# A change to a kernel

A Trainium2 kernel in raw Bass. Each change is traced through the code before it is run; then its result is given, and at the end why.

## The inputs

From the reference program:

~~~python
D_MODEL = 1024
BATCH = 1
SEQ = 256
DEPTH = 2
N_A_LAYERS = DEPTH // 2
N_B_LAYERS = DEPTH - N_A_LAYERS
A_CHUNK = 128
A_GROUPS = 8
A_WIDTH = 2 * D_MODEL
A_GROUP_DIM = A_WIDTH // A_GROUPS
B_HEADS = 16
B_HEAD_DIM = D_MODEL // B_HEADS
B_BLOCK = 256
B_TOPK = 3
B_QCHUNK = 32
N_EXPERTS = 64
TOP_K = 8
N_GROUPS = 8
TOPK_GROUPS = 4
EXPERT_DIM = 256
SHARED_DIM = 256
ROUTED_SCALE = 2.5
MOE_ROW_BLOCK = 128
RMS_EPS = 1e-6
LN_EPS = 1e-5
NEG_INF = -1e30
POOL_GROUPS = 4
POOL_GROUP_DIM = 128
POOL_WIDTH = POOL_GROUPS * POOL_GROUP_DIM
POOL_WINDOWS = (2, 4, 8, 16)
LRU_HEADS = 10
LRU_HEAD_DIM = 128
LRU_WIDTH = LRU_HEADS * LRU_HEAD_DIM
CONV_WIDTH = 4
LRU_C = 8.0
D_FF = 2816
EPS = 1e-6
IN_WIDTH = POOL_WIDTH + 2 * LRU_WIDTH + 2 * D_MODEL
_drawn_inputs = setup_inputs
def setup_inputs(seed=0):
    out = dict(first_inputs(seed))
    for name, value in second_inputs(seed + 1).items():
        if name != "x":
            out[name + "_2"] = value
    return out
def setup_inputs(seed=0):
    import zlib
    import numpy as np
    out = dict(_drawn_inputs(seed))
    spreads = {}
    factors = {'norm_mix': 8.0,
     'norm_ffn': 2.809,
     'a_b_in': 8.0,
     'a_ln_g': 8.0,
     'a_ln_b': 8.0,
     'a_b_s': 8.0,
     'kv_norm': 8.0,
     'kv_ada_b': 8.0,
     'norm_ffn1_2': 4.689,
     'norm_mix_2': 3.841,
     'pool_b_2': 54.765,
     'conv_b_2': 3.251,
     'lru_b_a_2': 48.228,
     'lru_b_x_2': 24.067,
     'norm_ffn2_2': 5.632,
     'final_norm_2': 8.777}
    for name, (base, spread) in spreads.items():
        noise = np.random.default_rng([zlib.crc32(name.encode()), seed]).standard_normal(out[name].shape)
        drawn = base * np.exp(spread * noise) if base else spread * noise
        out[name] = __import__('jax').numpy.asarray(drawn.astype(out[name].dtype))
    for name, factor in factors.items():
        out[name] = (out[name] * factor).astype(out[name].dtype)
    return out
~~~

## The kernel

This version passes the check below. Parts that the changes do not touch are left out, as marked.

~~~python
from contextlib import ExitStack
import concourse.bass as bass
from concourse import mybir
from concourse.alu_op_type import AluOpType as ALU
ACT = mybir.ActivationFunctionType
AX = mybir.AxisListType
F32 = mybir.dt.float32
F32R = mybir.dt.float32r
BF16 = mybir.dt.bfloat16
I32 = mybir.dt.int32
D = 1024
S = 256
NE = 64
# ... lines 14 to 24 left out
class Mark:
    def __init__(self, sem, value):
        self.sem = sem
        self.value = value
def flat(marks):
    out = []
    for m in marks:
        if isinstance(m, Mark):
            out.append(m)
        elif m is not None:
            out += flat(m)
    return out
class Queue:
    def __init__(self, sem):
        self.sem = sem
        self.ops = []
        self.told = 0
        self.seen = {}
    def do(self, build, *after, tell=True):
        top = {}
        for m in flat(after):
            if self.seen.get(m.sem.name, 0) < m.value:
                self.seen[m.sem.name] = m.value
                top[m.sem.name] = m
        self.ops.append(("op", list(top.values()), build, self.sem if tell else None))
        if tell:
            self.told += 1
            return Mark(self.sem, self.told)
        return None
    def dma(self, sem, count, out, in_, *after):
        self.do(lambda e: e.dma_start(out, in_).then_inc(sem, 16), *after, tell=False)
        return Mark(sem, 16 * count)
    def blk(self, build, *waits, tell=None, note=False):
        self.ops.append(("op", list(waits), build, self.sem if note else tell))
        if note:
# ... lines 60 to 70 stand in the diff
        self.ops, inner = [], self.ops
        if otherwise:
            otherwise()
        self.ops, outer = keep, self.ops
        self.ops.append(("when", reg, value, inner, outer, less))
# ... lines 76 to 88 stand in the diff
                for w in op[1]:
                    if isinstance(w, Mark):
                        e.wait_ge(w.sem, w.value)
                    else:
                        e.wait_ge(w[0], self.r[w[1]])
# ... lines 94 to 121 stand in the diff
                if op[4]:
                    with e.Else():
                        self._replay(e, op[4])
def program(nc, I, out, upto=None, start=None):
    ctx = ExitStack()
    with ctx:
        _program(nc, ctx, I, out, upto, start)
def _program(nc, ctx, I, out, upto, start):
    def sb(name, shape, dt=F32):
        return ctx.enter_context(nc.sbuf_tensor("b_" + name, shape, dt))
    def sem(name):
        return ctx.enter_context(nc.semaphore("m_" + name))
    pe = Queue(sem("pe"))
    act = Queue(sem("act"))
    dve = Queue(sem("dve"))
    pool = Queue(sem("pool"))
    sp = Queue(sem("sp"))
    X = sb("x", [128, 8, S])
# ... lines 140 to 149 left out
    UH = sb("uh", [128, NA, 512], F32R)
    UL = sb("ul", [128, NA, 512], F32R)
    SA = sb("sa", [128, 2, 512])
    GG = sb("gg", [128, D])
    R = sb("r", [128, S])
# ... lines 155 to 166 left out
    SL = sb("sl", [128, 128])
    SLI = sb("sli", [128, 128], I32)
    IDB = sb("idb", [128, 128], BF16)
    M0 = sb("m0", [128, 1])
    C32 = sb("c32", [128, 4])
    ZR = sb("zr", [128, 1])
    TH = sb("th", [128, 8])
    SREP = sb("srep", [128, 8, 32])
    PICK = sb("pick", [128, 4])
    COL = sb("col", [128, 4, 128])
    AC = sb("ac", [128, 8, 8])
# ... lines 178 to 180 left out
    def bank(b):
        return PS[:, b, :]
    def f32(ap):
        return ap.bitcast(F32)
    def mm(o, l, r, start, stop, *after, tell=False):
        return pe.do(lambda e: e.matmul(o, l, r, start=start, stop=stop, skip_group_check=True),
                     *after, tell=tell)
    def transpose(o, i, *after, tell=False, start=True):
        k = i.shape[0]
        return pe.do(lambda e: e.matmul(o, i, IDN[0:k, 0:k], start=start, stop=True, is_transpose=True,
                                        skip_group_check=True), *after, tell=tell)
    def a_fn(o, i, fn, *after, bias=0.0, scale=1.0, accum=None):
        return act.do(lambda e: e.activation(o, i, fn, bias=bias, scale=scale, accum_out=accum)
                      if accum is not None else e.activation(o, i, fn, bias=bias, scale=scale), *after)
    def v_tt(o, a, b, op, *after):
        return dve.do(lambda e: e.tensor_tensor(o, a, b, op), *after)
    def v_ts(o, a, s1, s2, op0, op1, *after):
        return dve.do(lambda e: e.tensor_scalar(o, a, s1, s2, op0, op1), *after)
    def v_t1(o, a, s1, op0, *after):
        return dve.do(lambda e: e.tensor_scalar(o, a, s1, None, op0), *after)
    def v_stt(o, a, s, b, op0, op1, *after):
        return dve.do(lambda e: e.scalar_tensor_tensor(o, a, s, b, op0, op1), *after)
    def v_cs(o, a, b, init, *after):
        return dve.do(lambda e: e.tensor_tensor_scan(o, a, b, init, ALU.mult, ALU.add), *after)
    def v_cp(o, a, *after):
        return dve.do(lambda e: e.tensor_copy(o, a), *after)
    bank_free = [[] for _ in range(8)]
    sm_in = {}
    def load_small(q, name, o, i, *after):
        if name not in sm_in:
            sm_in[name] = [sem("in_" + name), 0]
        s = sm_in[name]
        s[1] += 1
        return q.dma(s[0], s[1], o, i, *after)
# ... lines 215 to 231 left out
    for s, names in enumerate(stacks):
# ... lines 233 to 265 left out
    k_sl = v_cp(SL[:], SLI[:], k_sli)
    k_idb = v_cp(IDB[:], IDN[:], k_idn)
    a = dve.do(lambda e: e.memset(C32[:, 0:2], -32.0))
    k_c32 = dve.do(lambda e: e.memset(C32[:, 2:4], 0.0))
    k_zr = dve.do(lambda e: e.memset(ZR[:], 0.0))
# ... lines 271 to 274 left out
    m = a_fn(SCOL, bank(7)[:, 0:8], ACT.Silu, m)
    bank_free[7] = [m]
    k_sc = v_cp(SREP[:], SCOL.unsqueeze(2).to_broadcast([128, 8, 32]), m)
# ... lines 278 to 283 left out
        bank_free[b] = [c]
# ... lines 285 to 294 left out
    class Stream:
        def __init__(self):
# ... lines 297 to 310 left out
            self.sems = [sem(f"ring{i}") for i in range(NX)]
        def load(self):
            while len(self.tiles) < len(plan):
                kind, src, j = plan[len(self.tiles)]
                pos = self.pos
                if self.held is not None:
                    pos, self.held = self.held, None
                elif kind == "gate":
                    pos = 3 * self.turn[self.expert % 5 if self.expert < NE - 1 else 0]
                    self.expert += 1
                elif kind == "router":
                    pos = (pos + 2) // 3 * 3
                if pos >= (NX if kind in ("gate", "up", "down") else NLOW):
                    pos = 0
                if kind == "router":
                    self.expert, self.turn = 0, [1, 2, 0, 3, 4] if pos == 0 else [2, 0, 1, 3, 4]
                    kind = "split"
                old = self.last.get(pos)
                if old is not None and old not in self.freed:
                    return self.again(pos)
                gate = [] if pos < NLOW else self.mid if pos < NMID else self.high[pos - NMID] if pos < NX - 1 \
                    else self.spare
                if gate is None:
                    return self.again(pos)
                t = Tile()
                t.kind, t.slot = kind, pos
                t.n, t.h, t.j = len(self.tiles), [], j
                t.size = src.shape[1] * src.shape[2]
                t.space = MEM[:, 2048 * pos:]
                if pos == NX - 1:
                    t.space = MEM[:, 2048 * NMID:]
                elif pos >= NMID:
                    t.space = WT[:, 2048 * (pos - NMID):]
                t.ring = t.space[:, 0:t.size]
                self.count[pos] += 1
                t.here = sp.dma(self.sems[pos], self.count[pos], t.ring.rearrange("p (j f) -> p j f", j=j), src,
                                self.freed.get(old), gate)
                self.last[pos] = t.n
                self.pos = pos + 1
                self.tiles.append(t)
        def again(self, pos):
            self.held = pos
        def split(self):
            end = self.halves + self.burst
            while self.at < len(self.tiles) and self.at <= self.taken + self.look and self.halves < end:
# ... lines 356 to 367 left out
                ml = q.do((lambda l, src, h: lambda e: e.tensor_tensor(l, src, f32(h), ALU.subtract))(l, src, h),
# ... lines 369 to 393 left out
    def up(t, b, ready, tokens=False, hs=None, halves=(0, 1)):
        o = bank(b)
        xh, xl = hs or (HH, HL)
        for k in halves:
            first = k == 0
            h, l, mh, ml, _ = t.h[k]
            h3 = h.rearrange("p (j f) -> p j f", j=4)
            l3 = l.rearrange("p (j f) -> p j f", j=4)
            for w3, mw, rs in ((h3, mh, (xh, xl)), (l3, ml, (xh,))):
                for j in range(4):
                    for c in range(2):
                        for r in rs:
                            end = w3 is l3 and j == 3 and c == 1
                            half = slice(128 * c, 128 * (c + 1))
# ... lines 408 to 414 left out
    def down(t, banks, uh, ul, ready, first, last):
        parts = []
        for k in range(2):
            h, l, mh, ml, _ = t.h[k]
# ... lines 419 to 498 left out
        bank_free[b] = [v]
# ... lines 500 to 516 left out
        bank_free[b] = [st["r"]]
# ... lines 518 to 533 left out
    def modulated(a_cols, b_cols, ready, hs=None, free=None, low=(dve, dve)):
        xh, xl = hs or (HH, HL)
        free = free if hs else hfree[0]
# ... lines 537 to 569 left out
        def f(c):
            b = base + c // 2
            k = factor if isinstance(factor, float) else factor[:, c:c + 1]
            x = X[:, c, :]
            m = v_stt(x, bank(b)[:, 256 * (c % 2):256 * (c % 2) + 256], k, x, ALU.mult, ALU.add,
                      marks[c], st["x"][c], st["xr"][c], ready)
            if c % 2:
                bank_free[b] = [m]
            st["x"][c], st["xr"][c] = [m], []
# ... lines 579 to 584 left out
    class Ada:
# ... lines 586 to 588 left out
        def step(self):
            j = self.j
            self.j += 1
            if j == 0:
                ada_end()
            t = W.take("raw")
            for g in range(4):
                m = mm(bank(2)[32 * g:32 * (g + 1), :], SREP[:, j, :], t.ring[:, 512 * g:512 * (g + 1)],
                       j == 0, j == 7, t.here, k_sc, bank_free[2] if j == 0 else None, tell=g == 3)
            W.done_raw(t, m)
            if j == 7:
                r = v_cp(ROW, bank(2), m, row_free[0])
                bank_free[2] = [r]
                def rest():
                    for i in range(4):
                        m = mm(bank(3)[:, 4 * i:4 * i + 4], ROW[:, 128 * i:128 * (i + 1)], PICK[:], i == 0, True,
                               r, k_pick, bank_free[3] if i == 0 else None, tell=i == 3)
                    row_free[0] = [m]
                    self.then(m)
                ada_rest.append(rest)
    def to_cols(m, half, o, bias, norm=None, extra=None):
# ... lines 610 to 612 left out
        bank_free[3] = [v]
        return v if norm is None else v_stt(o, o, 1.0, norm, ALU.add, ALU.mult, v, col_m)
    A1, B1, A2, B2, A3, B3, G1, G2 = [AC[:, i, :] for i in range(8)]
# ... lines 616 to 619 left out
        def f(m):
            ac["b1"] = to_cols(m, 0, B1, ada_b(i, 0), extra=ac.get("read1"))
            ac["a1"] = to_cols(m, 1, A1, ada_b(i, 1), cols("norm_mix", 8 * i, 8), extra=ac.get("read1"))
        return f
    def then_g1(i):
        def f(m):
            ac["g1"] = to_cols(m, 0, G1, ada_b(i, 2), extra=ac.get("g1_read"))
            ac["b2"] = to_cols(m, 1, B2, ada_b(i, 3), extra=ac.get("read2"))
        return f
    def then_g2(i):
        def f(m):
            ac["a2"] = to_cols(m, 0, A2, ada_b(i, 4), cols("norm_ffn", 8 * i, 8), extra=ac.get("read2"))
            ac["g2"] = to_cols(m, 1, G2, ada_b(i, 5), extra=ac.get("g2_read"))
# ... lines 633 to 650 left out
    def gmlp():
# ... lines 652 to 669 left out
        def emit():
# ... lines 671 to 721 left out
            for kind, x in seq:
# ... lines 723 to 730 left out
                if i < 8:
# ... lines 732 to 735 left out
                    v = v_tt(vi, pair(bank(b)), BV[i // 4][:, 256 * (i % 4):256 * (i % 4) + 256].unsqueeze(1)
                             .to_broadcast([128, 2, 256]), ALU.add, m, bv)
# ... lines 738 to 751 left out
                elif i < 16:
# ... lines 753 to 755 left out
                    m = up(t, b, hm)
# ... lines 757 to 761 left out
                    if i < 12:
                        tt, n = (i - 8) // 2, (i - 8) % 2
                        vn.append(v_ts(V[:, tt, 1024 * n:1024 * (n + 1)], V[:, tt, 1024 * n:1024 * (n + 1)],
                                       MV[:, tt, 0:1], MV[:, tt, 1:2], ALU.subtract, ALU.mult, sq))
# ... lines 766 to 780 left out
        def spatial(g, V, UT, T1, T2, WT, vn, ut, k12):
# ... lines 782 to 790 left out
            for k in range(2):
# ... lines 792 to 797 left out
                p = v_stt(z.rearrange("p (a b) -> p a b", a=2),
                          bank(b)[:, 256 * k:256 * (k + 1)].rearrange("p (a b) -> p a b", a=2),
                          col("ln_g", c), w.unsqueeze(1).to_broadcast([128, 2, 128]), ALU.mult, ALU.add, m, q)
# ... lines 801 to 806 left out
    def swiglu_plan(groups):
# ... lines 808 to 814 left out
        for _, _, s in seq:
            plan.append(s)
        return seq
    def swiglu(seq, n, hm, factors, after=None):
        u = {}
        held = []
        def evacuate(kind, i, m):
            w = SA[:, i % 2, :]
            b = 2 * (i % 2) + (kind == "b")
            if kind == "a":
                v = v_tt(pair(w), pair(bank(b)), two(R[:]), ALU.mult, m, st["r"], sa_free[i % 2])
                bank_free[b] = [v]
                g = a_fn(w, w, ACT.Silu, v)
# ... lines 828 to 836 left out
        for kind, i, _ in seq:
            t = W.take("split")
            if kind == "d":
# ... lines 840 to 842 left out
                if i == 1 and after:
                    after()
                continue
            m = up(t, 2 * (i % 2) + (kind == "b"), hm)
# ... lines 847 to 855 left out
    def moe(l):
# ... lines 857 to 859 left out
        for e in range(NE):
            plan.append(("gate", I["moe_w_gate"][l, e].rearrange("(j p) f -> p j f", p=128), 8))
            plan.append(("up", I["moe_w_up"][l, e].rearrange("(j p) f -> p j f", p=128), 8))
# ... lines 863 to 865 left out
        def area(n):
            at[0] += n
            return MC[:, at[0] - n:at[0]]
        X3 = [area(1024).bitcast(BF16).rearrange("p (t d) -> p t d", t=2) for _ in range(3)]
        D1 = area(768)
        LG = D1[:, 0:256]
        GT = D1[:, 256:384].rearrange("p (t g k) -> p t g k", t=2, g=8)
        GE = D1[:, 384:512].rearrange("p (t g k) -> p t g k", t=2, g=8)
        M8 = D1[:, 512:640].rearrange("p (g k) -> p g k", k=8)
        TRI = D1[:, 640:704].rearrange("p (g k) -> p g k", g=8)
        ON8 = D1[:, 704:768]
        CT = D1[:, 256:704]
        SCO = area(128).rearrange("p (t e) -> p t e", t=2)
        CHF = area(128)
        CH = CHF.rearrange("p (t e) -> p t e", t=2)
        BI = area(64)
        GS = area(16).rearrange("p (t g) -> p t g", t=2)
        RK = area(16).rearrange("p (t g) -> p t g", t=2)
        GM = area(16).rearrange("p (t g) -> p t g", t=2)
        V8 = area(16).rearrange("p (t k) -> p t k", t=2)
        MR = area(128).rearrange("p (t e) -> p t e", t=2)
        WT2 = area(128).rearrange("p (t e) -> p t e", t=2)
        WD = area(128).rearrange("p (t e) -> p t e", t=2)
        W3 = area(192).bitcast(BF16).rearrange("p (t e c) -> p t e c", t=2, c=3)
        RNK = area(130).rearrange("p (t e) -> p t e", t=2)
# ... lines 891 to 897 stand in the diff
        XT = area(256)
        SG = area(64)
        HK = area(64)
        HT = area(64)
        PP = area(128).bitcast(BF16).rearrange("p (t s) -> p t s", t=2)
        PG = area(64).bitcast(BF16).rearrange("p (t s) -> p t s", t=2)
        assert at[0] <= MS - 256
        OH = UH[:, 0:2, :].rearrange("p a b -> p (a b)")
        OL = UL[:, 0:2, :].rearrange("p a b -> p (a b)")
        PTS = UH[:, 2, 0:256]
        XR = MEM[:, 2048 * NMID:2048 * NMID + 2048].rearrange("p (t d) -> p t d", t=2)
        sems = {k: sem(f"{k}_{l}") for k in ("PT", "C", "G", "Dd", "F", "E", "aS", "aT", "aP", "aH0", "aH1", "aH2", "aH3",
                                             "vP", "vQ", "vW", "vH", "vM", "vX", "vL", "vR", "W", "PG")}
        sPT, sC, sG, sD, sF, sE, aS, aT, aP, aH0, aH1, aH2, aH3, vP, vQ, vW, vH, vM, vX, vL, vR, sW, sPG = sems.values()
        aH = [aH0, aH1, aH2, aH3]
        def logits(hm):
            t = W.take("split")
            first = True
            for k in range(2):
                h, lo, mh, ml, _ = t.h[k]
                h3 = h.rearrange("p (j f) -> p j f", j=4)
                l3 = lo.rearrange("p (j f) -> p j f", j=4)
                for w3, mw, rs in ((h3, mh, (HH, HL)), (l3, ml, (HH,))):
                    for j in range(4):
                        for r in rs:
                            end = w3 is l3 and j == 3
# ... lines 924 to 928 left out
        def constants():
# ... lines 930 to 933 left out
            return tri, pool.do(lambda e: e.tensor_copy(PTS, ZR[:].to_broadcast([128, 256])), k_zr, flat(ufree))
        def route(m, bi, tri, zero, xp):
            free = st["scr"]
            c = v_cp(LG[0:64, :], bank(7)[0:64, 0:256], m, free)
            next(xp)
# ... lines 939 to 941 left out
            s = a_fn(SCO, bank(7)[:, 0:128].rearrange("p (t e) -> p t e", t=2), ACT.Sigmoid, m, free)
            bank_free[7] = [s]
            ch = v_tt(CH, SCO, BI.unsqueeze(1).to_broadcast([128, 2, 64]), ALU.add, s, bi)
            for g in range(16):
                m = dve.do((lambda g: lambda e: e.max(M8[:, g, :], CHF[:, 8 * g:8 * g + 8]))(g), ch)
            gs = v_tt(GS.rearrange("p t g -> p (t g)").unsqueeze(2), M8[:, :, 0:1], M8[:, :, 1:2], ALU.add, m)
            mine = GS.unsqueeze(3).to_broadcast([128, 2, 8, 8])
            other = GS.unsqueeze(2).to_broadcast([128, 2, 8, 8])
            a = v_tt(GT, other, mine, ALU.is_gt, gs)
            b = v_tt(GE, other, mine, ALU.is_equal, gs)
            c = v_tt(GE, GE, TRI.unsqueeze(1).to_broadcast([128, 2, 8, 8]), ALU.mult, b, tri)
# ... lines 953 to 955 left out
            n = v_ts(RK, GM, 1.0, 1e30, ALU.subtract, ALU.mult, g)
            gm = GM.rearrange("p t g -> p (t g)").unsqueeze(2).to_broadcast([128, 16, 8])
            rk = RK.rearrange("p t g -> p (t g)").unsqueeze(2).to_broadcast([128, 16, 8])
# ... lines 959 to 966 left out
            for c in range(8):
                mm(bank(c // 2)[:, 256 * (c % 2):256 * (c % 2) + 256], OH[:, 128 * c:128 * (c + 1)], PTS, c % 2 == 0,
# ... lines 969 to 979 left out
            r0 = dve.do(lambda e: e.memset(RNK[:, :, NE:NE + 1], -1000.0), free)
            r = v_stt(RNK[:, :, 0:NE], bank(7)[:, 128:256].rearrange("p (t e) -> p t e", t=2), 1000.0, MR, ALU.add, ALU.mult,
                      m, q)
            r = v_t1(RNK[:, :, 0:NE], RNK[:, :, 0:NE], -1000.0, ALU.add, r)
            c = v_tt(CT[0:1, :].rearrange("p (e i) -> p e i", i=7),
                     bank(7)[0:1, 256:320].unsqueeze(2).to_broadcast([1, 64, 7]),
                     TH[0:1, 0:7].unsqueeze(1).to_broadcast([1, 64, 7]), ALU.is_gt, m, d, x2, k_th)
            bank_free[7] = [c]
            c = dve.do(lambda e: e.tensor_reduce(NBF[0:1, 0:NE], CT[0:1, :].rearrange("p (e i) -> p e i", i=7), AX.X,
                                                 ALU.add), c)
            c = dve.do(lambda e: e.tensor_reduce(NBF[0:1, NE:NE + 1], NBF[0:1, 0:NE], AX.X, ALU.add), c)
            c = v_t1(NBF[0:1, NE:NE + 1], NBF[0:1, NE:NE + 1], NE - 1.0, ALU.add, c)
            nb = v_cp(NBX[0:1, 0:NE + 1], NBF[0:1, 0:NE + 1], c)
            w1 = v_cp(W3[:, :, :, 0:1], WT2.unsqueeze(3), w)
            w2 = v_tt(WD, WT2, W3[:, :, :, 0:1].rearrange("p t e c -> p t (e c)"), ALU.subtract, w1)
            w3 = v_cp(W3[:, :, :, 1:2], WD.unsqueeze(3), w2)
            w4 = v_tt(W3[:, :, :, 2:3], WD.unsqueeze(3), W3[:, :, :, 1:2], ALU.subtract, w3)
            yield [r, r0], nb, [w4]
        def x_parts(tm, rc):
            free = st["scr"]
            d = []
            parts = []
            for t in range(2):
                for n in range(2):
                    f = slice(512 * n, 512 * (n + 1))
                    src, r = bank(2 * t + n), RC[:, t:t + 1]
                    a = a_fn(X3[0][:, t, f], src, ACT.Copy, tm[2 * t + n], rc, free, scale=r)
                    parts.append((t, n, f, src, r, a))
            yield
            for t, n, f, src, r, a in parts:
                m = a_fn(XR[:, t, f], src, ACT.Copy, free, scale=r)
                bank_free[2 * t + n] = [m]
                d.append(m)
            d = [pool.do((lambda t: lambda e: e.tensor_tensor(XR[:, t, :], XR[:, t, :], X3[0][:, t, :],
                                                              ALU.subtract))(t), d[2 * t + 1], a) for t in range(2)]
            st["rc_free"] = st["rc_free"] + [m]
            yield
            s = []
            for t in range(2):
                a = a_fn(X3[1][:, t, :], XR[:, t, :], ACT.Copy, d[t])
                s.append(pool.do((lambda t: lambda e: e.tensor_tensor(X3[2][:, t, :], XR[:, t, :], X3[1][:, t, :],
                                                                      ALU.subtract))(t), a))
            yield s
        def blocks(rank, nb, w3, xp, z, between, shared):
            def gather(after):
                for j in range(8):
                    for tt in range(2):
                        for c in range(3):
                            i = 3 * tt + c
                            pe.blk((lambda j, tt, c, i: lambda e: e.matmul(
# ... lines 1030 to 1043 stand in the diff
                for k in range(2):
                    for c in range(4):
                        end = k == 1 and c == 3
                        pe.blk((lambda k, c: lambda en: en.matmul(
# ... lines 1048 to 1054 stand in the diff
                marks = []
                for j in range(8):
                    for c in range(4):
                        once = j == 0 and c == 0
                        end = j == 7 and c == 3
                        m = pe.blk((lambda j, c: lambda en: en.matmul(
# ... lines 1061 to 1112 stand in the diff
                                                                     CUR[:, tt:tt + 1], None, ALU.is_equal))(tt),
                             *((k_sl, *after) if tt == 0 else ()), tell=vP if tt else None)
            def pool_body(e, last):
                def part(half):
                    def f():
# ... lines 1118 to 1226 stand in the diff
            W.split()
            tri, z = constants()
            tm = [None] * 4
            table(ACT.Sqrt)
            for c in range(8):
                st["res"](c)
                squares_fast(c)
                for t in range(2):
                    b = 2 * t + c // 4
                    tm[b] = transpose(bank(b)[:, 128 * (c % 4):128 * (c % 4) + 128], X[:, c, 128 * t:128 * (t + 1)],
                                      st["x"][c], bank_free[b] if c % 4 == 0 else None, tell=True)
                st["xr"][c] = st["xr"][c] + [tm[b]]
            W.burst, W.relieve = 2, (0, 1)
            W.split()
            W.burst = 99
            rstd(4)
            rc = st["rc"]
            table(ACT.Sigmoid)
            xp = x_parts(tm, rc)
            next(xp)
            hm = modulated(A2, B2, [ac["a2"], ac["b2"]], low=(dve, pool))
            ac["read2"] = flat(hm)
            lm = logits(hm)
            W.split()
            routed = route(lm, bi, tri, z, xp)
            next(routed)
            table(ACT.Silu)
            xp = next(xp)
            W.spare = xp
            w = SA[:, 0, :]
            t = W.take("split")
            a = up(t, 4, hm)
            W.relieve = ()
            first = [half[4] for half in t.h]
            t = W.take("split")
            W.lend(*first)
            g = a_fn(w, bank(4), ACT.Silu, a, sa_free[0])
            bank_free[4] = [g]
            rank, nb, w3 = next(routed)
            up(t, 6, hm, halves=(0,))
            p = []
            def between():
                b = up(t, 6, hm, halves=(1,))
                W.lend(*[i for i in range(NH) if W.high[i] is None])
# ... lines 1271 to 1274 left out
            def shared(k):
                if k == 0:
                    down.append(W.take("raw"))
                for c in range(8):
                    x = mm(bank(c // 2)[:, 256 * (c % 2):256 * (c % 2) + 256],
                           down[0].ring[:, 1024 * k + 128 * c:1024 * k + 128 * (c + 1)],
                           w[:, 256 * k:256 * (k + 1)], False, False, down[0].here, p, tell=c == 7)
# ... lines 1282 to 1284 left out
            m, fin, ym = blocks(rank, nb, w3, xp, z, between, shared)
            for i in range(4, 8):
                bank_free[i] = [m, *fin]
            W.hfree = [flat([W.freed[W.last[p]] for p in range(NMID, NX) if p in W.last])] * NH
# ... lines 1289 to 1291 left out
            st["scr"] = [m, *fin, ym[7]]
# ... lines 1293 to 1295 left out
    def attention():
# ... lines 1297 to 1314 left out
        def emit():
            free = st["scr"]
            row_free[0] = flat([row_free[0], free])
# ... lines 1318 to 1324 left out
            ac["g2_read"] = flat(st["x"])
            for _ in range(2):
                adakv.step()
            rstd(4)
            hm = modulated(A1, B1, [ac["a1"], ac["b1"]])
            ac["read1"] = flat(hm)
            for _ in range(2):
                adakv.step()
            evq, evk = [], []
            for i in range(4):
# ... lines 1335 to 1337 left out
                m = up(t, b, hm)
                e = v_cp(QT[:, 2 * i:2 * i + 2, :], pair(bank(b)), m, free)
                bank_free[b] = [e]
                evq.append(e)
                if i < 2:
                    adakv.step()
                    adakv.step()
                if i == 2:
                    ada_end()
                    h2 = modulated(A3, B3, [ac["a3"], ac["b3"]], (H2, L2), free)
                    ac["read3"] = flat(h2)
            hfree[0] = [m]
            for i in range(8):
                t = W.take("split")
                b = 4 + i % 2
                if i < 4:
                    m = up(t, b, h2, hs=(H2, L2))
                    e = v_cp(KT[:, 2 * i:2 * i + 2, :], pair(bank(b)), m, free)
                else:
                    m = up(t, b, h2, tokens=True, hs=(H2, L2))
                    f = 256 * (i - 4)
                    e = v_cp(VV[:, :, f:f + 256], bank(b).rearrange("p (t f) -> p t f", t=2), m, free)
                bank_free[b] = [e]
                evk.append(e)
                if i >= 3:
                    fill[i - 3][0].step()
            hlast = m
            pfree = [[free], [free]]
            tfree = [[free], [free]]
            om = {}
            def scores(h):
                r = slice(64 * (h % 2), 64 * (h % 2) + 64)
# ... lines 1370 to 1404 left out
            def values(h, e, y):
# ... lines 1406 to 1410 left out
                o0, o1 = o[:, 64 * k:64 * k + 64], o[:, 256 + 64 * k:256 + 64 * k + 64]
# ... lines 1412 to 1466 left out
    def store(gain):
        o = sem("out")
# ... lines 1469 to 1502 left out
    def twice(norm, gain):
# ... lines 1504 to 1509 left out
        free = st["scr"]
# ... lines 1511 to 1568 left out
    def ffn(l, gain, wu, wd, norm=None):
        groups = [((wu, i), (wu, NG + i), (wd, i)) for i in range(NG)]
        seq = swiglu_plan(groups)
        def emit():
# ... lines 1573 to 1576 left out
            else:
# ... lines 1578 to 1580 left out
                hm, factors, after = twice(norm, cols(gain, 8 * l, 8))
# ... lines 1582 to 1584 left out
    def hybrid(l):
# ... lines 1586 to 1596 left out
        for _, _, s in seq:
# ... lines 1598 to 1606 left out
        def emit():
            free = st.get("scr")
# ... lines 1609 to 1899 left out
    with nc.Block() as block:
        @block.tensor
        def _(e):
            pe.replay(e)
        @block.scalar
        def _(e):
            act.replay(e)
        @block.vector
        def _(e):
            dve.replay(e)
        @block.gpsimd
        def _(e):
            pool.replay(e)
        @block.sync
        def _(e):
# ... lines 1915 to 1939 left out
~~~

## The check

Each version is built for the chip and then run in the instruction-level simulator with its race detector on. The run must end, and the outputs must be finite and agree with the reference within bounds. A version can fail by a data race, a semaphore race, a deadlock, NaN or inf, wrong values, a read of memory that it has not written, or a refusal by the build. The simulator fills memory that was never written with NaN and refuses most reads of bytes that still belong to an earlier tile.

## Change 1, to the kernel above

~~~diff
--- before.py
+++ after.py
@@ -60,11 +60,13 @@
             self.told += 1
             return Mark(self.sem, self.told)
         return None
-    def loop(self, count, body):
+    def fetch(self, count):
+        self.ops.append(("fetch", count))
+    def loop(self, body):
         self.ops, keep = [], self.ops
         body()
         self.ops, inner = keep, self.ops
-        self.ops.append(("loop", count, inner))
+        self.ops.append(("loop", inner))
     def when(self, reg, value, body, otherwise=None, less=False):
         self.ops, keep = [], self.ops
         body()
@@ -76,13 +78,20 @@
     def one_of_four(self, reg, body):
         self.when(reg, 2, lambda: self.when(reg, 0, body(0), body(1)),
                   lambda: self.when(reg, 2, body(2), body(3)), less=True)
-    def step(self):
-        self.ops.append(("step",))
-    def restart(self):
-        self.ops.append(("restart",))
+    def set(self, **values):
+        for name, value in values.items():
+            self.ops.append(("set", name, value))
+    def add(self, name, value=1):
+        self.ops.append(("add", name, value))
+    def mask(self, to, name, bits):
+        self.ops.append(("mask", to, name, bits))
     def replay(self, e):
-        self.r = None
+        self.r = {}
         self._replay(e, self.ops)
+    def _reg(self, e, name):
+        if name not in self.r:
+            self.r[name] = e.alloc_register(f"{self.sem.name}_{name}")
+        return self.r[name]
     def _replay(self, e, ops):
         for op in ops:
             if op[0] == "op":
@@ -94,28 +103,19 @@
                 ins = op[2](e)
                 if op[3] is not None:
                     ins.then_inc(op[3], 1)
-            elif op[0] == "restart":
-                if self.r is None:
-                    self.r = {k: e.alloc_register(f"{self.sem.name}_{k}")
-                              for k in ("n0", "n1", "n2", "n3", "q1", "o1", "g", "p1", "p2", "k")}
-                for k, v in (("n0", 0), ("n1", 1), ("n2", 2), ("n3", 3), ("q1", 3), ("o1", 1), ("g", 1),
-                             ("p1", 1), ("p2", 2)):
-                    e.reg_mov(self.r[k], v)
-            elif op[0] == "step":
-                r = self.r
-                e.reg_alu(r["q1"], r["n0"], 3, ALU.bitwise_and)
-                e.reg_alu(r["o1"], r["n0"], 1, ALU.bitwise_and)
-                for k in ("n0", "n1", "n2", "n3"):
-                    e.reg_add(r[k], r[k], 1)
-                e.reg_alu(r["p1"], r["n3"], 1, ALU.logical_shift_right)
-                e.reg_add(r["p2"], r["p1"], 1)
-                e.reg_add(r["g"], r["n1"], 2)
-                e.reg_alu(r["g"], r["g"], 2, ALU.logical_shift_right)
+            elif op[0] == "set":
+                self._reg(e, op[1])
+                e.reg_mov(self.r[op[1]], op[2])
+            elif op[0] == "add":
+                e.reg_add(self.r[op[1]], self.r[op[1]], op[2])
+            elif op[0] == "mask":
+                e.reg_alu(self._reg(e, op[1]), self.r[op[2]], op[3], ALU.bitwise_and)
+            elif op[0] == "fetch":
+                e.load(self._reg(e, "k"), op[1])
             elif op[0] == "loop":
-                e.load(self.r["k"], op[1])
                 with e.If_ne(self.r["k"], 0):
                     with e.Fori(0, self.r["k"]):
-                        self._replay(e, op[2])
+                        self._replay(e, op[1])
             else:
                 with (e.If_lt if op[5] else e.If_eq)(self.r[op[1]], op[2]):
                     self._replay(e, op[3])
@@ -891,7 +891,7 @@
         SW = area(2)
         CUR = area(2)
         WS = area(2)
-        JK = area(20)
+        JK = area(32)
         NBF = area(66)
         NBX = area(66).bitcast(I32)
         XM = area(512).rearrange("p (j h s) -> p j h s", j=8, h=2)
@@ -1030,14 +1030,14 @@
                                 bank(5)[:, 64 * j:64 * j + 64], X3[c][:, tt, 128 * j:128 * (j + 1)],
                                 PG[:, tt, :], start=i == 0, stop=i == 5, skip_group_check=True))(j, tt, c, i),
                                 *(after if i == 0 and j == 0 else ()), tell=sG if i == 5 and j == 7 else None)
-            def combine(k1, note=False):
+            def combine(note=False):
                 marks = []
                 for c in range(8):
                     for k, o in enumerate((OH, OL)):
                         marks.append(pe.blk((lambda c, o, k: lambda e: e.matmul(
                             bank(c // 2)[:, 256 * (c % 2):256 * (c % 2) + 256], o[:, 128 * c:128 * (c + 1)], PTS,
                             start=False, stop=k == 1, skip_group_check=True))(c, o, k),
-                            *(((vL, k1), (aP, k1)) if c == 0 and k == 0 else ()),
+                            *(((vL, "n2"),) if c == 0 and k == 0 else ()),
                             tell=sF if c == 7 and k == 1 else None, note=note and c % 2 == 1 and k == 1))
                 return [marks[4 * (c // 2) + 3] for c in range(8)]
             def down_block(td):
@@ -1048,7 +1048,7 @@
                             bank(7)[32 * c:32 * c + 32, 0:256], HT[:, 32 * k:32 * k + 32],
                             td.ring[:, 1024 * k + 256 * c:1024 * k + 256 * c + 256], start=k == 0, stop=k == 1,
                             skip_group_check=True))(k, c),
-                            *((td.here, (aT, "n1"), (vL, "n1")) if k == 0 and c == 0 else ()),
+                            *((td.here, (aT, "n2"), (vL, "n2")) if k == 0 and c == 0 else ()),
                             tell=sE if end else None)
             def pe_body(e, tg, td, first):
                 gu = tg.space[:, 0:4096].rearrange("p (a k) -> p a k", a=2)
@@ -1061,52 +1061,59 @@
                             bank(4)[32 * c:32 * c + 32, 0:128].rearrange("p (a f) -> p a f", a=2),
                             XT[:, 32 * j:32 * j + 32], gu[:, :, 256 * j + 64 * c:256 * j + 64 * c + 64],
                             start=j == 0, stop=j == 7, skip_group_check=True))(j, c),
-                            *((tg.here, tg.up.here, (vX, "n1")) if once else ()),
+                            *((tg.here, tg.up.here, (vX, "n2")) if once else ()),
                             tell=sC if end else None, note=once and first)
                         marks.append(m)
                 for tt in range(2):
                     pe.blk((lambda tt: lambda en: en.matmul(
                         bank(6)[:, 64:67], PP[:, tt, :], W3[:, tt, e, :], start=tt == 0, stop=tt == 1,
-                        skip_group_check=True))(tt), *(((vQ, "n2"), (aT, "n1")) if tt == 0 else ()),
+                        skip_group_check=True))(tt), *(((vQ, "n2"), (aT, "n2")) if tt == 0 else ()),
                         tell=sW if tt == 1 else None)
-                pe.when("o1", 0, lambda: gather(((vP, "n3"),)))
                 if td is not None:
-                    pe.when("q1", 0, lambda: combine("n1"))
+                    def odd():
+                        pe.add("n3", 2)
+                        gather(((vP, "n3"),))
+                        pe.when("q", 3, combine)
+                    pe.when("o", 1, odd)
                     down_block(td)
                 for k in range(2):
                     pe.blk((lambda k: lambda en: en.matmul(
                         bank(6)[64 * k:64 * k + 64, 0:64], HK, IDN[:].rearrange("p (a k s) -> p a k s", a=2, k=2)[:, :, k, :],
                         start=True, stop=True, skip_group_check=True))(k),
-                        *(((vH, "n1"),) if k == 0 else ()), tell=sD if k == 1 else None)
+                        *(((vH, "n2"),) if k == 0 else ()), tell=sD if k == 1 else None)
                 for tt in range(2):
                     m = pe.blk((lambda tt: lambda en: en.matmul(
                         bank(4)[:, 128 + 128 * tt:256 + 128 * tt], PP[:, tt, :], IDB[:], start=True, stop=True,
                         skip_group_check=True))(tt), *(((aP, "n2"),) if tt == 0 else ()),
                         tell=sPT if tt == 1 else None, note=tt == 0 and first)
                     marks.append(m)
-                pe.step()
+                pe.add("n2")
+                pe.mask("q", "n2", 3)
+                pe.mask("o", "n2", 1)
                 return marks
-            def act_stack(w):
+            def act_stack(*w):
                 def variant(q):
                     def f():
                         p = slice(32 * q, 32 * q + 32)
                         if q == 0:
                             act.blk(lambda en: en.activation(PTS, bank(4)[:, 128:384], ACT.Copy, scale=M0[:]),
-                                    w, (sF, "g"), tell=aP)
+                                    *w, (sF, "g"), tell=aP)
+                            act.add("g")
                         else:
-                            act.blk(lambda en: en.activation(PTS[p, :], bank(4)[p, 128:384], ACT.Copy), w, tell=aP)
+                            act.blk(lambda en: en.activation(PTS[p, :], bank(4)[p, 128:384], ACT.Copy), *w, tell=aP)
                         for c in range(4):
                             act.blk((lambda c: lambda en: en.activation(
                                 OH[p, 256 * c:256 * c + 256], bank(7)[32 * c:32 * c + 32, 0:256], ACT.Copy))(c),
-                                *(((sE, "n1"),) if c == 0 else ()), tell=aH[c])
+                                *(((sE, "n2"),) if c == 0 else ()), tell=aH[c])
                     return f
-                act.one_of_four("q1", variant)
+                act.one_of_four("q", lambda v: variant((v + 1) % 4))
             def act_body(first):
-                act.blk(lambda en: en.activation(SG, bank(4)[:, 0:64], ACT.Silu), (sC, "n1"), tell=aS)
+                act.blk(lambda en: en.activation(SG, bank(4)[:, 0:64], ACT.Silu), (sC, "n2"), tell=aS)
                 if not first:
-                    act_stack((vH, "n1"))
-                act.blk(lambda en: en.activation(HT, bank(6)[:, 0:64], ACT.Copy), (sD, "n1"), tell=aT)
-                act.step()
+                    act_stack((vH, "n2"))
+                act.blk(lambda en: en.activation(HT, bank(6)[:, 0:64], ACT.Copy), (sD, "n2"), tell=aT)
+                act.add("n2")
+                act.mask("q", "n2", 3)
             def pick(half, *after):
                 for tt in range(2):
                     pool.blk((lambda tt: lambda en: en.tensor_scalar(PG[:, tt, 32 * half:32 * half + 32], SL[:, 0:32],
@@ -1118,109 +1125,126 @@
                         pg = PG[:, :, 32 * half:32 * half + 32].unsqueeze(2).to_broadcast([128, 2, 4, 32])
                         pool.blk(lambda en: en.tensor_tensor(PP.rearrange("p t (c s) -> p t c s", c=4), pg, pg,
                                                              ALU.mult), (vP, "n1"), (sPT, "n1"), tell=vQ)
+                        if half == 0:
+                            pool.add("g")
                         if last:
                             pool.blk(lambda en: en.tensor_tensor(CUR.unsqueeze(2), RNK[:, :, e + 1:e + 2],
-                                                                 C32[:, 2:4].unsqueeze(2), ALU.add), (sG, "p1"),
+                                                                 C32[:, 2:4].unsqueeze(2), ALU.add), (sG, "g"),
                                      tell=vR)
                         else:
-                            pool.blk(lambda en: en.tensor_tensor(CUR, CUR, C32[:, 0:2], ALU.add), (sG, "p1"), tell=vR)
-                        pick(half, (vR, "n2"), (vQ, "n1"))
+                            pool.blk(lambda en: en.tensor_tensor(CUR, CUR, C32[:, 0:2], ALU.add), (sG, "g"), tell=vR)
+                        pick(half, (vR, "n1"), (vQ, "n1"))
                     return f
-                pool.when("o1", 0, part(0), part(1))
-                pool.step()
-            def inputs(half, k, *after):
-                if half == 0:
-                    a = A2.unsqueeze(2).to_broadcast([128, 8, 64])
-                    dve.blk(lambda en: en.tensor_tensor(XM.rearrange("p j h s -> p j (h s)"),
-                                                        bank(5).rearrange("p (j s) -> p j s", j=8), a, ALU.mult),
-                            (sG, k), tell=vM)
+                pool.when("o", 0, part(0), part(1))
+                pool.add("n1")
+                pool.mask("o", "n1", 1)
+            def gathered():
+                a = A2.unsqueeze(2).to_broadcast([128, 8, 64])
+                dve.blk(lambda en: en.tensor_tensor(XM.rearrange("p j h s -> p j (h s)"),
+                                                    bank(5).rearrange("p (j s) -> p j s", j=8), a, ALU.mult),
+                        (sG, "g"), tell=vM)
+            def inputs(half, *after):
                 b = B2.unsqueeze(2).to_broadcast([128, 8, 32])
                 dve.blk(lambda en: en.tensor_tensor(XT.rearrange("p (j s) -> p j s", j=8), XM[:, :, half, :], b,
-                                                    ALU.add), (vM, "p1"), *after, tell=vX)
-            def dve_stack():
-                def variant(q):
-                    def f():
-                        p = slice(32 * q, 32 * q + 32)
-                        for c in range(4):
-                            dve.blk((lambda c: lambda en: en.tensor_tensor(
-                                OL[p, 256 * c:256 * c + 256], bank(7)[32 * c:32 * c + 32, 0:256],
-                                f32(OH[p, 256 * c:256 * c + 256]), ALU.subtract))(c),
-                                (aH[c], "n1"), tell=vL if c == 3 else None)
-                    return f
-                dve.one_of_four("q1", variant)
+                                                    ALU.add), *after, tell=vX)
+            def dve_stack(q):
+                p = slice(32 * q, 32 * q + 32)
+                for c in range(4):
+                    dve.blk((lambda c: lambda en: en.tensor_tensor(
+                        OL[p, 256 * c:256 * c + 256], bank(7)[32 * c:32 * c + 32, 0:256],
+                        f32(OH[p, 256 * c:256 * c + 256]), ALU.subtract))(c),
+                        (aH[c], "n1"), tell=vL if c == 3 else None)
             def dve_body(first):
-                def hidden():
+                def weight():
                     dve.blk(lambda en: en.tensor_reduce(WS[:, 0:1], bank(6)[:, 64:67], AX.X, ALU.add), (sW, "n1"),
                             tell=vW)
+                def hidden():
                     dve.blk(lambda en: en.scalar_tensor_tensor(HK, SG, WS[:, 0:1], bank(4)[:, 64:128], ALU.mult,
                                                                ALU.mult), (aS, "n1"), (vW, "n1"), tell=vH)
                 def even():
-                    inputs(1, None, (sC, "n1"))
+                    weight()
                     hidden()
+                    inputs(1)
                 def odd():
+                    weight()
                     hidden()
-                    inputs(0, "p2")
+                    dve.add("g")
+                    gathered()
+                    inputs(0, (vM, "g"))
+                def variant(v):
+                    def f():
+                        (odd if v % 2 == 0 else even)()
+                        dve_stack((v + 2) % 4)
+                    return f
                 if first:
                     even()
                 else:
-                    dve.when("o1", 0, odd, even)
-                    dve_stack()
-                dve.step()
+                    dve.one_of_four("q", variant)
+                dve.add("n1")
+                dve.mask("q", "n1", 3)
             free = flat(ufree)
-            for q in (pe, act, dve, pool):
-                q.restart()
+            pe.set(n2=2, n3=2, q=2, o=0)
+            act.set(n2=2, q=2, g=1)
+            dve.set(n1=1, q=1, g=2)
+            pool.set(n1=1, o=1, g=1)
             for i in range(2):
                 act.blk((lambda i: lambda en: en.activation(JK[:, i:i + 1], ZR[:], ACT.Copy))(i), z, *free, tell=aP)
-                dve.blk((lambda i: lambda en: en.tensor_copy(JK[:, 4 + i:5 + i], ZR[:]))(i), *free, tell=vL)
-            act.blk(lambda en: en.activation(JK[:, 2:3], ZR[:], ACT.Copy), tell=aT)
+                act.blk((lambda i: lambda en: en.activation(JK[:, 2 + i:3 + i], ZR[:], ACT.Copy))(i), tell=aT)
             for c in range(4):
                 act.blk((lambda c: lambda en: en.activation(JK[:, 8 + c:9 + c], ZR[:], ACT.Copy))(c), tell=aH[c])
-            for i, s in enumerate((sPT, sPT, sE, sG)):
-                dve.blk((lambda i: lambda en: en.tensor_copy(JK[:, 16 + i:17 + i], ZR[:]))(i), tell=s)
-            pool.blk(lambda en: en.tensor_tensor(PG, ZR[:].unsqueeze(2).to_broadcast([128, 2, 64]),
-                                                 ZR[:].unsqueeze(2).to_broadcast([128, 2, 64]), ALU.mult), *free, tell=sPG)
+            for i, s in enumerate((vL, vL, vL, sPT, sPT, sE, sE, sG, vX, vH, vM, sC, sD)):
+                dve.blk((lambda i: lambda en: en.tensor_copy(JK[:, 16 + i:17 + i], ZR[:]))(i), *free, tell=s)
+            z64 = ZR[:].unsqueeze(2).to_broadcast([128, 2, 64])
+            pool.blk(lambda en: en.tensor_tensor(PG, z64, z64, ALU.mult), *free, tell=sPG)
             pool.blk(lambda en: en.tensor_tensor(CUR.unsqueeze(2), RNK[:, :, 0:1], C32[:, 2:4].unsqueeze(2), ALU.add),
-                     *rank, k_c32, k_sl, tell=vR)
-            pick(0, (vR, "n1"), (sPG, "n1"))
-            gather(((vP, "n2"), *xp, *flat(bank_free[5])))
-            inputs(0, "p2")
+                     *rank, k_c32, k_sl, tell=sPG)
+            pick(0, Mark(sPG, 2))
+            gather((Mark(vP, 2), *xp, *flat(bank_free[5])))
+            gathered()
+            inputs(0, Mark(vM, 2))
             between()
             pe.do(lambda en: en.nop(), nb, w3, k_idb, k_idn, bank_free[4], bank_free[6], bank_free[7], tell=False)
             act.do(lambda en: en.nop(), nb, k_m0, tell=False)
             dve.do(lambda en: en.nop(), nb, tell=False)
             pool.do(lambda en: en.nop(), nb, tell=False)
+            act.fetch(NBX[0:1, NE:NE + 1])
             act_body(True)
-            act.loop(NBX[0:1, NE:NE + 1], lambda: act_body(False))
+            act.loop(lambda: act_body(False))
             act_stack((sPT, "n2"))
+            dve.fetch(NBX[0:1, NE:NE + 1])
             dve_body(True)
-            dve.loop(NBX[0:1, NE:NE + 1], lambda: dve_body(False))
-            dve_stack()
+            dve.loop(lambda: dve_body(False))
+            dve.one_of_four("q", lambda v: lambda: dve_stack((v + 2) % 4))
             prev = None
             for e in range(NE):
                 tg = W.take("gate")
                 tg.up = W.take("up")
                 td = W.take("down")
+                pe.fetch(NBX[0:1, e:e + 1])
                 marks = pe_body(e, tg, prev and prev[1], True)
                 if prev:
                     W.done_raw(prev[0], marks[0])
                     W.done_raw(prev[0].up, marks[0])
                     W.done_raw(prev[1], marks[-2])
-                pe.loop(NBX[0:1, e:e + 1], lambda: pe_body(e, tg, td, False))
-                pool.loop(NBX[0:1, e:e + 1], lambda: pool_body(e, False))
+                pe.loop(lambda: pe_body(e, tg, td, False))
+                pool.fetch(NBX[0:1, e:e + 1])
+                pool.loop(lambda: pool_body(e, False))
                 pool_body(e, True)
                 prev = (tg, td)
             pool_body(NE - 1, True)
-            pe.when("q1", 0, lambda: combine("n1"))
+            pe.when("q", 3, combine)
             shared(0)
             down_block(td)
             m = pe.blk(lambda en: en.matmul(bank(6)[:, 64:67], PP[:, 0, :], W3[:, 0, 0, :], start=True, stop=True,
-                                            skip_group_check=True), (aT, "n1"), note=True)
+                                            skip_group_check=True), (aT, "n2"), note=True)
             for t in (tg, tg.up, td):
                 W.done_raw(t, m)
             fin = [a_fn(JK[:, 14:15], ZR[:], ACT.Copy), v_cp(JK[:, 15:16], ZR[:]),
                    pool.do(lambda e: e.tensor_tensor(JK[:, 13:14], ZR[:], ZR[:], ALU.add))]
             shared(1)
-            return m, fin, combine("n2", True)
+            pe.blk(lambda en: en.nop(), (aP, "n2"))
+            pe.add("n2")
+            return m, fin, combine(True)
         def emit():
             bi = load_small(sp, "rbias", BI, I["moe_bias"][l].unsqueeze(0).to_broadcast([128, 64]), st["scr"])
             W.burst = 1
~~~

### Trace

1. Hunks in order.
- Queue: `loop(count, body)` splits into `fetch(count)` and `loop(body)`; `step`/`restart` become `set`, `add`, `mask`; registers are allocated lazily by `_reg`.
- `JK` grows from 20 to 32 words, moving later areas of MC.
- `combine` waits only `(vL, "n2")`; down_block, gate and transpose waits move n1→n2 on aT, vL, vX, vH; gather and combine move into `odd`.
- ACT: thresholds n1→n2 for sC, vH, sE, sD; `g` counts by addition; the variant becomes (v+1)%4.
- Pool: sG against `g`, vR against n1.
- DVE: `gathered` splits off; even blocks run weight, hidden, inputs; sC and vM waits leave `inputs`.
- Preamble: more pre-increments, and CUR tells sPG. Tail: a PE nop on aP, then `add n2`, then combine.

2. Block numbering: i = 0 first, N blocks in all. Old registers at i: n1=i+1, n2=i+2, n3=i+3, q1=(i-1)&3, o1=(i-1)&1, p1=(i+3)>>1, p2=p1+1, g=(i+3)>>2 (1 at i=0). New PE: n2=i+2, q=(i+2)&3, o=i&1. Gather old: o1==0, i odd; new: `pe.when("o", 1, odd)`, i odd. Combine old: i=1,5,9; new q==3 gives i=1,5,9. Block 0 has td None and o=0, so nothing is lost by moving gather under `td is not None`. n3 starts at 2: i=1 waits vP≥4, i=3 waits 6, the old i+3.

3. vP supply: the first pick gives 1, and pool body j gives j+2. Initial gather waits `Mark(vP, 2)`, supplied by pool body 0. That body needs vP≥1, sPT≥1 (two pre-told) and sG≥1 (one pre-told). No cycle. Last odd block i=N-1 waits N+2; Pool runs N+1 bodies, giving N+2. Closed.

4. Pool: o=(i+1)&1 starts at 1, so part(1) first, as before. g: i=0 gives 1, i=1 gives 2, i=2 gives 2, i=3 gives 3, equal to p1. vR is no longer told at the start: body i tells its (i+1)th, and `pick(half, (vR, "n1"), ...)` waits i+1. Does the first pick see CUR written? The PG fill and CUR both tell sPG, and pick waits `Mark(sPG, 2)`. Pool program order does not order its cores, and this count needs both writes. At i=N odd, g=(N+3)/2, and sG is 2+(N-1)/2, the same.

5. Shifted counts with their pre-increments:
- sC: 1 + (i+1) = i+2 after block i; ACT waits n2=i+2.
- sD: 1 + (i+1); ACT waits i+2.
- sE: 2 + i downs after block i; act_stack at i waits i+2. At the end N downs give N+2.
- aT: 2 + i before block i; PE waits i+2. The final n2=N+2 meets 2+N.
- vX: 1 + initial + one per body = i+2 before block i; PE waits i+2.
- vH: 1 + (i+1); PE and ACT wait i+2.
- vL: 3 + (i-1) stacks before the down at i = i+2.
- aP 2, sPT 2, sG 1 and aH 1 each are unchanged.
The DVE tuple has three vL, two sPT, two sE, then sG, vX, vH, vM, sC, sD: 13 entries, columns 16..28 of JK, inside 32.

6. Could a DVE pre-increment and a PE increment meet the same wait in either order? PE's first sC follows vX≥2, and that second vX is told by `inputs`, issued on DVE after the whole tuple. ScalarE and VectorE are strict FIFO per the Trainium skill's PSUM page. PE's sD and sPT follow vH≥2, later still. sG's first PE increment follows vP≥2, which depends on pool body 0's sG≥1, so the pre-increment comes first. sE's first real increment is in block 1. Closed.

7. Does combine without aP read PTS too early? At odd i it reads the PTS/OH/OL written by stack i-1. PE in block i-1 already executed the PT matmul's `(aP, "n2")`, value i+1, which is exactly the dropped wait. For i=1 that is only the pre-told count, with vL≥3 also pre-told, and PTS is zeros by the `z` that ACT's first preamble op waits on. The products then add from OH and OL against zero; their contents come from `ufree` data as before. For the optional combine after the loops, block N-1 waited aP≥N+1. The tail nop waits aP≥N+2 = 2+N stacks, then n2=N+3 and vL = 3+N. Is a nop's wait useful on PE? `e.wait_ge` precedes it on the sequencer, so matmuls after it are issued only once aP has arrived. Closed.

8. ACT variants: q=(i+2)&3, (v+1)%4=(i-1)&3, the old index. Variant 0 at i=1 waits sF≥1 and adds; i=5 waits 2; old g gave 1 and 2. The add sits inside the If body, executed only there. sF's supply, combine at i=1, precedes block 1's sD. `*w` unpacks one tuple, legal at each call.

9. DVE: q=(i+1)&3; v even means i odd, so `odd` runs. Stack (v+2)%4=(i-1)&3. The stack waits `(aH[c], "n1")`=i+1, supply 1+i. After the loop q=(N+1)&3 is still right.
Gather input: g=2 initially, `gathered` waits sG≥2; at i=1 g=3, sG=3 after that block's gather; `inputs(0, (vM, "g"))` waits 3 with vM = 1+2. Initial `Mark(vM, 2)` = pre-told + gathered.

10. Even blocks: `inputs(1)` has no wait. Two hazards arise. XT overwrites the operand of gate matmuls of block i: the preceding hidden waited aS≥i+1, and ACT tells that only after sC≥i+2, so those matmuls are done. XM read-after-write on the same engine, which the VectorE page warns is not protected by DRAIN: the preceding `inputs(0, ...)` waited vM for that very write. WS read-after-write keeps `(vW, "n1")`. XM write after the inputs(1) read is a same-engine write-after-read, ordered by the `(sG, "g")` wait: PE's gather of that block comes behind its `(vX, "n2")` wait. Does hidden-before-inputs form a cycle? Hidden waits sW(i), which needs vQ and aT of body i-1, not vX(i+1). No.

11. PSUM contention: bank 6 reduce at i follows sW(i), which follows aT≥i+2, so ACT's HT read has ended; PE's next bank 6 write waits vH. Bank 4: hidden follows aS, act_stack follows vH, and PT writes follow aP≥i+2. Bank 7: OL reads follow aH[c] chunk by chunk, as before. DVE reads chunk c while ACT may read chunk c+1, in different 32-partition quadrants.

12. Registers: `set` runs before any add or when; q and o exist on each engine that tests them; k is fetched before each loop, and the intervening body never writes k. PE's fetch comes after the nop waiting `nb`, as do the ACT, DVE and Pool fetches. PE has five registers against ten. Nested If in `odd` has the form `one_of_four` already had. New layers reset values through `set`, while semaphores are per layer.

13. Space: JK adds 12 words, 48 bytes, under `assert at[0] <= MS - 256`. MS is on a left-out line, so this bound cannot be checked. NBX and XM remain 4-byte aligned.

14. Weighing: every threshold equals its old one plus its extra pre-increment, and every removed wait has an earlier one on the same queue. The riskiest new access is unguarded `inputs(1)` on XT, closed by hidden's `(aS, "n1")` behind `(sC, "n2")`. The remaining doubt is the unseen MS and builder limits. The forecast is a pass.

Verdict before the run: it passes the check (chance of passing: 88 in 100).

### Result

The version passed the check.

## Why change 1 passed

A near version failed with a data race:

~~~text
RaceCondition: Single-core race (core 0)
READ(b_mem) without proper synchronization with prior op WRITE(b_mem) which is Activation instruction #876, but this READ is only synchronized with Activation instructions through #875.
Prior Instruction I-49582 : ACT Activation wait:S[m_Dd_0]>=R[Activation_m_act_n2] out=[dt.float32@b_mem_set+26988:[[28672, 128], [1, 64]]] in=[dt.float32@psum_set+3072:[[4096, 128], [1, 64]], 0, 1, 0] func=ActivationFunctionType.Copy  update:S[m_aT_0]++1
[cut]
~~~

From that version to this one:

~~~diff
--- before.py
+++ after.py
@@ -1049,5 +1049,5 @@
                             td.ring[:, 1024 * k + 256 * c:1024 * k + 256 * c + 256], start=k == 0, stop=k == 1,
                             skip_group_check=True))(k, c),
-                            *((td.here, (vL, "n2")) if k == 0 and c == 0 else ()),
+                            *((td.here, (aT, "n2"), (vL, "n2")) if k == 0 and c == 0 else ()),
                             tell=sE if end else None)
             def pe_body(e, tg, td, first):
~~~

The weakest place is the last `down_block(td)`, after the expert loops. It reads `HT`, which ACT writes from `bank(6)[:, 0:64]` and reports on `aT`. Inside `pe_body` the routing-weight matmul waits `(aT, "n2")` before `down_block`, so there the second wait is redundant. After the loops nothing on PE ahead of it waits for the last `HT`: `combine` and the visible part of `shared(0)` wait other marks.

With N blocks, `aT` has 2 pre-told counts and N real ones, and PE's `n2` is N+2. So `(aT, "n2")` in `down_block` requires exactly the last copy. `(vL, "n2")` asks for N+2 = 3+(N-1), the DVE stack of block N-1. That stack waits for `aH`, told before that block's `HT` copy.

The near version lacks only this `aT` wait. Its message names the ACT Copy from PSUM, 64 columns wide, waiting `m_Dd_0` and updating `m_aT_0`: the `HT` write. The reader is synchronized through #875, one short of #876. The reader is cut off; likely it is this last `down_block`.

The rule comes from the message: a read must be synchronized with the prior write. The old kernel had `(aT, "n1")` with one pre-told count, N+1 at the end, the same protection.

The trace in hindsight. Step 5 decided it: "The final n2=N+2 meets 2+N" is the exact count, though it never says that the last `down_block` has no other `aT` wait.

Step 10 is wrong in this: "which needs vQ and aT of body i-1". `aT` does come from ACT body i-1 (2+i). But `vQ` has no pre-told count, and i+2 is reached by Pool body i+1. That body needs `sPT` i+2, told by PE block i-1, `vP` i+2 and earlier gathers, and none of these needs the `vX` count that DVE body i tells, so no cycle arises and the conclusion stands.

Step 13 left `MS` open, and step 7 relied on left-out lines for the contents of `OH` and `OL`; the pass settles both for the check, not for a chip.

To carry over. When waits in a body shared by a loop and a tail are moved or thinned, check each call site alone: a wait that an earlier instruction makes redundant inside the loop may be the only one guarding the final operand in the tail.
